# A change to a kernel

A Trainium2 kernel in raw Bass. Each change is traced through the code before it is run; then its result is given, and at the end why.

## The inputs

From the reference program:

~~~python
D_MODEL = 1024
BATCH = 1
SEQ = 256
DEPTH = 1
DEC_BATCH = 1
DEC_SEQ = 512
PAST_LEN = 128
GRID_W = 64
N_MEM = 256
ATT_HEADS = 8
ATT_KV_HEADS = 2
HEAD_DIM = 64
ATT_WIDTH = ATT_HEADS * HEAD_DIM
KV_WIDTH = ATT_KV_HEADS * HEAD_DIM
Q_BLOCK = 128
ROPE_THETA = 10000.0
ROPE_AXIS_DIM = HEAD_DIM // 2
CONV_WIDTH = D_MODEL - ATT_WIDTH
CONV_KSIZE = 31
MIX_WIDTH = ATT_WIDTH + CONV_WIDTH
IN_WIDTH = ATT_WIDTH + 2 * KV_WIDTH + 2 * CONV_WIDTH
MEM_HEADS = 4
MEM_HEAD_DIM = D_MODEL // MEM_HEADS
N_GROUPS = 4
EXPERTS_PER_GROUP = 8
N_EXPERTS = N_GROUPS * EXPERTS_PER_GROUP
TOP_K = 2
D_EXPERT = 256
LN_EPS = 1e-5
RMS_EPS = 1e-6
DEEPNORM_ALPHA = (2.0 * DEPTH) ** 0.25
DEEPNORM_BETA = (8.0 * DEPTH) ** -0.25
kernel_name = 'hybrid_bidir_encoder_gqa_conformer_hmoe'
~~~

The reference program's inputs, by name, type and shape:

~~~text
x_prompt: float32 [1, 256, 1024]
x_sample: float32 [1, 512, 1024]
mem_prompt: float32 [1, 256, 1024]
mem_sample: float32 [1, 256, 1024]
ln_in_g: float32 [1024]
ln_in_b: float32 [1024]
ln_mem_g: float32 [1024]
ln_mem_b: float32 [1024]
w_in: float32 [1, 1024, 1792]
q_norm_g: float32 [1, 64]
k_norm_g: float32 [1, 64]
conv_w: float32 [1, 31, 512]
conv_b: float32 [1, 512]
conv_ln_g: float32 [1, 512]
conv_ln_b: float32 [1, 512]
w_mix_out: float32 [1, 1024, 1024]
ln1_g: float32 [1, 1024]
ln1_b: float32 [1, 1024]
w_cq: float32 [1, 1024, 1024]
w_ck: float32 [1, 1024, 1024]
w_cv: float32 [1, 1024, 1024]
w_co: float32 [1, 1024, 1024]
ln2_g: float32 [1, 1024]
ln2_b: float32 [1, 1024]
w_router_g: float32 [1, 1024, 4]
b_router_g: float32 [1, 4]
w_router_e: float32 [1, 4, 1024, 8]
b_router_e: float32 [1, 4, 8]
w_e_gate: float32 [1, 32, 1024, 256]
w_e_up: float32 [1, 32, 1024, 256]
w_e_down: float32 [1, 32, 256, 1024]
ln3_g: float32 [1, 1024]
ln3_b: float32 [1, 1024]
~~~

## The kernel

This version passes the check below. Parts that the changes do not touch are left out, as marked.

~~~python
from contextlib import ExitStack
import concourse.bass as bass
from concourse import mybir
F32 = mybir.dt.float32
I32 = mybir.dt.int32
U32 = mybir.dt.uint32
ALU = mybir.AluOpType
ACT = mybir.ActivationFunctionType
AX = mybir.AxisListType
P = 128
D = 1024
KC = D // P
SEQS = ((0, 256), (256, 512))
T = sum(n for _, n in SEQS)
NT = T // P
TILES = [(s, i) for s, (t0, n) in enumerate(SEQS) for i in range(t0 // P, (t0 + n) // P)]
HEADS, KV_HEADS, HD = 8, 2, 64
PAIRS = HEADS // KV_HEADS
NQK = HEADS + KV_HEADS
CONV, TAPS = 512, 31
# ... lines 21 to 26 stand in the diff
GROUPS, EPG = 4, 8
NE = GROUPS * EPG
FE = 256
NR = GROUPS + NE
LN_EPS, RMS_EPS = 1e-5, 1e-6
ALPHA = 2.0 ** 0.25
C = P
BLOCKS = T // C
MAX_OVER = (2 * T - 1) // C
PAIRS_OVER = (MAX_OVER + 1) // 2
# ... lines 37 to 41 left out
SLOT = KC * 512
def weight_slabs(w_in, w_mix, w_ck, w_cv, w_cq, w_co):
    return [("a", w_in[:, 768:1280]), ("g", w_in[:, 1280:1792]), ("q", w_in[:, 0:512]), ("kv", w_in[:, 512:768]),
# ... lines 45 to 49 left out
def self_units():
    out, n = [], 0
    for s, (t0, length) in enumerate(SEQS):
# ... lines 53 to 55 left out
                    out.append((n, s, pair + PAIRS * half, i, length))
                n += 1
    return out
def cross_units():
    out, n = [], 0
    for s, (t0, length) in enumerate(SEQS):
        for h in range(MHEADS):
            for i in range(length // P):
                out.append((n, s, h, i, N_MEM))
# ... lines 65 to 75 stand in the diff
    def take(kind, key):
        banks = {"mm": (0, 1, 2, 3), "tr": (4, 5), "pv": (6, 7)}[kind]
        b = banks[turn.get(kind, 0) % len(banks)]
        turn[kind] = turn.get(kind, 0) + 1
        place[key] = (b, used[b])
        used[b] += 1
    for i in range(NT):
        for j in range(2):
            take("tr", ("hT", 0, i, j))
    take("tr", "cpar")
    for c in range(CC):
# ... lines 87 to 95 stand in the diff
                    take("mm", (what, s))
    for i in range(NT):
        take("tr", ("qT", i))
        take("tr", ("kT", i))
    for kind, units in (("s", SELF), ("x", CROSS)):
        if kind == "x":
            for i in range(NT):
                for j in range(2):
                    take("mm", ("mix", i, j))
            for i in range(MT):
                for j in range(2):
                    take("tr", ("hT", 1, i, j))
                for j in range(2):
                    take("tr", ("mT", i, j))
            for c in range(KC):
                take("mm", ("ck", c))
            for i in range(MT):
                for j in range(2):
                    take("mm", ("cv", i, j))
            for i in range(MT, NT):
                for j in range(2):
                    take("tr", ("hT", 1, i, j))
            for c in range(KC):
                for s in range(2):
                    take("mm", ("cq", c, s))
        for u in range(len(units)):
            take("mm", (kind + "S", u))
            take("tr", (kind + "T", u))
        for n in range(units[-1][0] + 1):
            for j in range(1 if kind == "s" else 2):
                take("pv", (kind + "O", n, j))
    for i in range(NT + 1):
        for j in range(2):
            if i < NT:
                take("mm", ("co", i, j))
        for j in range(2):
            if i >= 1:
                take("tr", ("hT", 2, i - 1, j))
    take("pv", "route")
    take("tr", "first")
    for key in ("rank", "count", "base", "list"):
        take("mm", key)
    return place, used
def encoder(nc, x, mem, w_slabs, lnp, rope_cos, rope_sin, q_gain, k_gain, cpar_dram, w_router, b_router,
            w_gate, w_up, w_down, y):
    place, bank_uses = plan_banks()
    slab_names = [n for n, _ in w_slabs]
    h2_dram = nc.dram_tensor("h2_rows", [T, D], F32).ap()
    pair_dram = nc.dram_tensor("pair_rows", [2 * T, D], F32).ap()
    table_dram = nc.dram_tensor("slot_table", [T * NE, 2], I32).ap()
    with ExitStack() as ctx:
        def sb(name, shape, dt=F32):
            return ctx.enter_context(nc.sbuf_tensor(name, shape, dt))
        def sem(name):
            return ctx.enter_context(nc.semaphore(name))
        ps = ctx.enter_context(nc.psum_tensor("ps", [P, 8, 512], F32))
        hres = sb("hres", [P, NT, D])
        hT = sb("hT", [P, KC * T])
        cat = sb("cat", [P, KC * T])
        early = sb("early", [P, 8192])
        scr = sb("scr", [P, 6144])
# ... lines 157 to 159 left out
        hTv = hT[:, :].rearrange("p (k t) -> p k t", k=KC)
        catv = cat[:, :].rearrange("p (k t) -> p k t", k=KC)
        upad = early[:, 0:CC * UW].rearrange("p (c t) -> p c t", c=CC)
        o = CC * UW
        qT = early[:, o:o + PAIRS * T].rearrange("p (c t) -> p c t", c=PAIRS)
        o += PAIRS * T
        kT = early[:, o:o + T]
        o += T
        vtok = early[:, o:o + NT * P].rearrange("p (i c) -> p i c", i=NT)
        assert o + NT * P <= 8192
        kmT = early[:, 0:4096].rearrange("p (k t) -> p k t", k=KC)
        vm = early[:, 4096:8192].rearrange("p (i c) -> p i c", i=MT)
        sig = scr[:, 0:CC * T].rearrange("p (c t) -> p c t", c=CC)
        raw = [a[:, o:o + 640].rearrange("p (h d) -> p h d", h=NQK) for a, o in
               [(scr, CC * T), (scr, CC * T + 640), (cat, 2304)] + [(ring[:, 0, :], 2048 + 640 * n) for n in range(3)]]
        rtmp = [scr[:, CC * T + 1280 + 320 * n:CC * T + 1280 + 320 * (n + 1)].rearrange("p (h d) -> p h d", h=NQK)
# ... lines 176 to 193 stand in the diff
        xT = [hT[:, D * (2 + n):D * (3 + n)].rearrange("p (k t) -> p k t", k=KC) for n in range(2)]
        yo = [hT[:, D * (4 + n):D * (5 + n)] for n in range(2)]
        hid = [memx[:, 256 * n:256 * (n + 1)].rearrange("p (k t) -> p k t", k=2) for n in range(2)]
        act_g = [memx[:, 512 + 256 * n:512 + 256 * (n + 1)].rearrange("p (k t) -> p k t", k=2) for n in range(2)]
        prow = [(cat if n % 2 == 0 else scr)[:, D * (n // 2):D * (n // 2 + 1)] for n in range(2 * NT)]
        hot = [hT[:, 4096 + NT * P * n:4096 + NT * P * (n + 1)].rearrange("p (t r) -> p t r", t=NT) for n in range(2)]
        ident = sb("ident", [P, P])
        ones = sb("ones", [P, P])
        ones_c = sb("ones_c", [P, P])
        before = sb("before", [P, P])
# ... lines 204 to 206 left out
        cpar_in = sb("cpar_in", [TAPS + 3, CONV])
        cpar = sb("cpar", [P, CC, TAPS + 3])
        epsv = sb("epsv", [P, 2])
# ... lines 210 to 219 left out
        wr = sb("wr", [P, KC, NR])
        br = sb("br", [P, NR])[:, :]
        tinit = sb("tinit", [P, T * NE // P * 2], I32)
# ... lines 223 to 230 left out
        rt, at = ring[:, 2, :], [0]
        def rv(*shape):
# ... lines 233 to 235 left out
            a = rt[:, at[0]:at[0] + n]
            at[0] += n
# ... lines 238 to 269 left out
        assert at[0] <= SLOT
        bank_full = [sem(f"bank_full{b}") for b in range(8)]
        bank_free = [sem(f"bank_free{b}") for b in range(8)]
        first_in = sem("first_in")
        slab_in = [sem(f"slab_in{n}") for n in range(3)]
        x_in = [sem(f"x_in{n}") for n in range(NT)]
        mem_in = [sem(f"mem_in{n}") for n in range(2)]
        gb_in, mgb_in, conv_in, small_in, rope_in = sem("gb_in"), sem("mgb_in"), sem("conv_in"), sem("small_in"), sem("rope_in")
        const_pool, const_ready = sem("const_pool"), sem("const_ready")
# ... lines 279 to 287 stand in the diff
        max_ready, inv_ready, prob_ready = sem("max_ready"), sem("inv_ready"), sem("prob_ready")
        h2_stored, route_exp, route_const, route_dve = sem("h2_stored"), sem("route_exp"), sem("route_const"), sem("route_dve")
        table_init, slots_ready, table_done, tab_in = sem("table_init"), sem("slots_ready"), sem("table_done"), sem("tab_in")
        counts_in, ctl_ready = sem("counts_in"), sem("ctl_ready")
        wexp_in = [sem(f"wexp_in{n}") for n in range(NB)]
        rows_in = [sem(f"rows_in{n}") for n in range(NB)]
        rows_out = [sem(f"rows_out{n}") for n in range(2)]
        gidx_ready, sidx_ready, index_seen = sem("gidx_ready"), sem("sidx_ready"), sem("index_seen")
        rowsT_full, rowsT_a, rowsT_d = sem("rowsT_full"), sem("rowsT_a"), sem("rowsT_d")
        gu_full, silu_done, hid_ready, down_full, yo_a, yo_d = (
            sem(n) for n in ("gu_full", "silu_done", "hid_ready", "down_full", "yo_a", "yo_d"))
        hot_ready, tab0_ready = sem("hot_ready"), sem("tab0_ready")
        prow_in = [sem(f"prow_in{n}") for n in range(2 * NT)]
        summed = sem("summed")
        prow_used, y_out, scaled = sem("prow_used"), sem("y_out"), sem("scaled")
        block = ctx.enter_context(nc.Block())
        def full(eng, key):
            b, n = place[key]
            eng.wait_ge(bank_full[b], n + 1)
            return ps[:, b, :]
        def was_read(eng, key):
            b, n = place[key]
            eng.wait_ge(bank_free[b], n + 1)
        def later(n):
            return not isinstance(n, int) or n >= 1
        def free(key):
            return bank_free[place[key][0]]
        slab_last = {"a": ("a", CC - 1, 1), "g": ("g", CC - 1, 1), "q": ("q", NT - 1), "kv": ("kv", NT - 1)}
# ... lines 316 to 327 left out
        def _(sp):
# ... lines 329 to 333 left out
            def chunks(w, in_dram=False):
                return w.rearrange("(k p) c -> p k c", p=P) if in_dram else w.rearrange("p (k c) -> p k c", k=KC)
            def load_slab(n):
                w = w_slabs[n][1]
                if n >= 3:
                    full(sp, slab_last[slab_names[n - 3]])
                dst = ring[:, n % 3, 0:KC * w.shape[1]].rearrange("p (k c) -> p k c", k=KC)
                sp.dma_start(dst, w.rearrange("(k p) c -> p k c", p=P)).then_inc(slab_in[n % 3], 16)
# ... lines 342 to 438 left out
        def pool_coef(pool, n, link):
# ... lines 440 to 446 left out
            nc.gpsimd.tensor_scalar(lnc[:, n % 2, 1:2], mv[:, n % 2, 0:1], lnc[:, n % 2, 0:1], -1.0,
                                    ALU.mult, ALU.mult).then_inc(ln_coef, 1)
        def pool_gain(pool, n):
            if n in SHORT:
                return
            rows, g, _ = ln_rows(n)
            gb_wait(pool, n)
            pool.wait_ge(ln_hat, shared(n))
            nc.gpsimd.tensor_tensor(rows, rows, g, ALU.mult).then_inc(ln_gain, 1)
        def act_hat(act, n):
            if n in SHORT:
                return
            rows, _, _ = ln_rows(n)
            act.wait_ge(ln_coef, n + 1)
            nc.scalar.activation(rows, rows, ACT.Identity, bias=lnc[:, n % 2, 1:2],
                                 scale=lnc[:, n % 2, 0:1]).then_inc(ln_hat, 1)
        def dve_stats(dve, n, link):
            rows, _, _ = ln_rows(n)
# ... lines 465 to 472 left out
        def dve_bias(dve, n, link):
            rows, g, b = ln_rows(n)
            gb_wait(dve, n)
            if n in SHORT:
# ... lines 477 to 479 left out
                nc.vector.scalar_tensor_tensor(out=rows, in0=rows, scalar=lnc[:, n % 2, 0:1], in1=b,
                                               op0=ALU.mult, op1=ALU.add).then_inc(ln_done, 1)
                return
            dve.wait_ge(ln_gain, shared(n))
            nc.vector.tensor_tensor(rows, rows, b, ALU.add).then_inc(ln_done, 1)
        def rotate(eng, e, i, tmp, link):
            pos = i - SEQS[TILES[i][0]][0] // P
            r, rs2 = raw[i], rqk[:, i, :, :]
            eng.wait_ge(rqk_ready, i + 1)
            rs = rs2[:, 1, :].rearrange("p (h a) -> p h a", a=1).to_broadcast([P, NQK, HD])
            link(e.tensor_tensor(r, r, rs, ALU.mult))
            if i >= 4:
                full(eng, ("kT", i - 4))
            out = rot[i % 4]
            qo = out[:, 0:HEADS * HD].rearrange("p (c a d) -> p a c d", c=PAIRS, a=2)
            ko = out[:, HEADS * HD:NQK * HD].rearrange("p (a c d) -> p a c d", a=2, c=1)
            for odd in range(2):
                for n, tabx, h0, h1 in ((0, qtab, 0, HEADS), (1, ktab, HEADS, NQK)):
                    for m in range(2):
                        t = tabx[:, pos, 2 * odd + m:2 * odd + m + 1, :].to_broadcast([P, h1 - h0, 32])
                        last = e.tensor_tensor(tmp[m][:, h0:h1, :], r[:, h0:h1, m:HD:2], t, ALU.mult)
                link(last)
                for a in range(2):
                    last = e.tensor_tensor(qo[:, a, :, odd:HD:2], tmp[0][:, 4 * a:4 * a + 4, :],
                                           tmp[1][:, 4 * a:4 * a + 4, :], ALU.add if odd else ALU.subtract)
                last = e.tensor_tensor(ko[:, :, 0, odd:HD:2], tmp[0][:, HEADS:NQK, :], tmp[1][:, HEADS:NQK, :],
                                       ALU.add if odd else ALU.subtract)
                if odd == 0:
                    link(last)
            last.then_inc(rot_ready[i in ROT_DVE], 1)
        def rotated(eng, i):
            by = (ROT_POOL, ROT_DVE)[i in ROT_DVE]
            eng.wait_ge(rot_ready[i in ROT_DVE], by.index(i) + 1)
        @block.gpsimd
        def _(pool):
            steps = [0]
            def link(ins):
                steps[0] += 1
                ins.then_inc(pool_step, 1)
                pool.wait_ge(pool_step, steps[0])
# ... lines 520 to 523 left out
            g.memset(ones_c[:, :], 1.0 / CONV).then_inc(const_pool, 1)
            g.memset(epsv[:, :], LN_EPS).then_inc(const_pool, 1)
# ... lines 526 to 531 left out
            g.memset(upad, 0.0).then_inc(const_ready, 1)
            g.iota(tvals[:, :, :, 0], pattern=[[P, NT], [0, 2]], base=0, channel_multiplier=1).then_inc(const_pool, 1)
            g.iota(tvals[:, :, :, 1], pattern=[[P, NT], [T, 2]], base=0, channel_multiplier=1).then_inc(const_pool, 1)
            pool.wait_ge(const_pool, 8)
            link(g.iota(tab[:, BLOCKS * NE * 2:], pattern=[[0, 2]], base=BIG, channel_multiplier=0))
            g.iota(tinit[:, :], pattern=[[0, T * NE // P * 2]], base=BIG, channel_multiplier=0).then_inc(const_ready, 1)
            def norms(ns, lag=1):
                for k, n in enumerate(ns):
# ... lines 540 to 545 left out
            pool.wait_ge(rope_in, 64)
            for tabx, gi in ((qtab, 0), (ktab, 1)):
                for m, (src, odd) in enumerate(((cos_raw, 0), (sin_raw, 1), (sin_raw, 0), (cos_raw, 1))):
                    gain = qkg[:, gi:gi + 1, odd:HD:2].to_broadcast([P, 4, 32])
                    link(g.tensor_tensor(tabx[:, :, m, :], src, gain, ALU.mult))
            pool.sem_inc(tabs_ready, 1)
            def factors(i):
                rs2 = rqk[:, i, :, :]
                pool.wait_ge(qkv_raw, i + 1)
                link(g.tensor_scalar(rs2[:, 0, :], ssq[:, i, :], 1.0 / HD, RMS_EPS, ALU.mult, ALU.add))
# ... lines 556 to 581 stand in the diff
                    pool.wait_ge(inv_ready, u0 + u + 1)
                    g.tensor_scalar(prob[u % 4][:, 0:width], prob[u % 4][:, 0:width], rinv[:, u % 4:u % 4 + 1],
                                    None, ALU.mult).then_inc(prob_ready, 1)
            normalise(SELF, 0)
            norms(sorted(LN_1 + LN_M))
            normalise(CROSS, len(SELF))
            for a, st in ((desc, (-1, EPG, EPG)), (eiota, (1, NE, 0)), (thr, (C, BLOCKS - 1, C)),
                          (bcol, (NE, BLOCKS - 1, NE - BLOCKS * NE)), (riota, (1, P, 0))):
                g.iota(a, pattern=[[st[0], st[1]]], base=st[2], channel_multiplier=0,
# ... lines 591 to 595 left out
            for a, row0 in ((tokf, 0), (pairf, T)):
# ... lines 597 to 599 left out
            last_token, last_pair = pool.to_reg(T - 1), pool.to_reg(2 * T - 1)
# ... lines 601 to 624 left out
            full(pool, ("co", NT - 1, 1))
# ... lines 626 to 633 left out
            for k in range(2):
                pool.wait_ge(slots_ready, k + 1)
                for i in range(NT):
                    g.indirect_dma_start(table_dram, bass.IndirectOffsetOnAxis(ap=slots[:, k, i:i + 1], axis=0),
                                         tvals[:, i, k, :], None, bounds_check=T * NE - 1,
# ... lines 639 to 668 left out
        def _(act):
            a = nc.scalar
            def transposed_out(key, dst, n=4):
                bank = full(act, key)
                a.activation(dst, bank[:, 0:n * P].rearrange("p (k t) -> p k t", k=n), ACT.Copy)
            act.wait_ge(const_ready, 1)
            def rows_T(layer, i):
                for j in range(2):
                    key = ("hT", layer, i, j)
                    bank = full(act, key)
                    dst = (catv if layer == 2 else hTv)[:, 4 * j:4 * j + 4, i * P:(i + 1) * P]
                    a.activation(dst, bank.rearrange("p (k t) -> p k t", k=4), ACT.Copy).then_inc(free(key), 1)
            def gate(c, s):
                t0, length = SEQS[s]
                u0 = t0 + PAD + 2 * PAD * s
                bank = full(act, ("a", c, s))
                a.activation(upad[:, c, u0:u0 + length], bank[:, 0:length], ACT.Copy).then_inc(free(("a", c, s)), 1)
                bank = full(act, ("g", c, s))
                a.activation(sig[:, c, t0:t0 + length], bank[:, 0:length], ACT.Sigmoid).then_inc(free(("g", c, s)), 1)
            rows_T(0, 0)
            rows_T(0, 1)
            for n in LN_X[2:]:
                act_hat(act, n)
            gate(0, 0)
            for i in range(2, NT):
                rows_T(0, i)
# ... lines 695 to 723 stand in the diff
                    src = bank.rearrange("p (k t) -> p k t", k=4) if n == 4 else bank[:, 0:P]
                    a.activation(dst, src, ACT.Copy).then_inc(free(key), 1)
            for i in range(NT):
                r = raw[i]
                bank = full(act, ("q", i))
                for h in range(HEADS):
                    a.activation(squares[i % 2][:, h * HD:(h + 1) * HD], bank[:, h * HD:(h + 1) * HD], ACT.Square,
                                 accum_out=ssq[:, i, h:h + 1])
                a.activation(r[:, 0:HEADS, :], bank.rearrange("p (h d) -> p h d", h=HEADS),
                             ACT.Copy).then_inc(free(("q", i)), 1)
                bank = full(act, ("kv", i))
                for h in range(KV_HEADS):
                    a.activation(squares[i % 2][:, (HEADS + h) * HD:(HEADS + h + 1) * HD],
                                 bank[:, h * HD:(h + 1) * HD], ACT.Square,
                                 accum_out=ssq[:, i, HEADS + h:HEADS + h + 1])
# ... lines 739 to 764 stand in the diff
                    s, h = next((s, h) for m, s, h, _, _ in units if m == n)
                    t0, length = SEQS[s]
                    if kind == "s":
                        key, half = ("sO", n, 0), h % 2 * HD
                        full(act, key)
                        b = place[key][0]
                        a.activation(catv[half:half + HD, h // 2, t0:t0 + length],
                                     ps[half:half + HD, b, 0:length], ACT.Copy).then_inc(free(key), 1)
                    else:
                        for j in range(2):
                            key = ("xO", n, j)
                            bank = full(act, key)
                            a.activation(hTv[:, 2 * h + j, t0:t0 + length], bank[:, 0:length],
                                         ACT.Copy).then_inc(free(key), 1)
                for u, (n, s, h, i, width) in enumerate(units):
                    last = u - S_AHEAD - 2
                    if last >= 0 and units[last][0] != units[last + 1][0]:
                        head_out(units[last][0])
                        done.append(units[last][0])
                    act.wait_ge(max_ready, u0 + u + 1)
                    if u >= 4:
                        full(act, (kind + "T", u - 4))
                    key = (kind + "S", u)
                    a.activation(prob[u % 4][:, 0:width], ps[:, place[key][0], 0:width], ACT.Exp,
                                 bias=nmax[:, u % 4:u % 4 + 1],
                                 accum_out=rsum[:, u % 4:u % 4 + 1]).then_inc(free(key), 1)
                for n in range(units[-1][0] + 1):
                    if n not in done:
                        head_out(n)
            exps("s", SELF, 0)
            def mem_T(i):
                for j in range(2):
                    key = ("mT", i, j)
                    bank = full(act, key)
                    a.activation(mT[:, 4 * j:4 * j + 4, i * P:(i + 1) * P], bank.rearrange("p (k t) -> p k t", k=4),
                                 ACT.Copy).then_inc(free(key), 1)
# ... lines 801 to 807 left out
            for c in range(KC):
                bank = full(act, ("ck", c))
                a.activation(kmT[:, c, :], bank, ACT.Copy).then_inc(free(("ck", c)), 1)
            for i in range(MT):
                for j in range(2):
                    bank = full(act, ("cv", i, j))
                    a.activation(vm[:, i, 512 * j:512 * (j + 1)], bank, ACT.Copy).then_inc(free(("cv", i, j)), 1)
            for i in range(MT, NT):
                rows_T(1, i)
            for c in range(KC):
                for s, (t0, length) in enumerate(SEQS):
                    bank = full(act, ("cq", c, s))
                    a.activation(catv[:, c, t0:t0 + length], bank[:, 0:length], ACT.Copy,
                                 scale=MHD ** -0.5).then_inc(free(("cq", c, s)), 1)
# ... lines 822 to 828 left out
            for i in range(NT):
                was_read(act, ("hT", 2, i, 1))
                a.activation(hres[:, i, :], hres[:, i, :], ACT.Copy, scale=ALPHA).then_inc(scaled, 1)
# ... lines 832 to 835 left out
            def block_act_T(j, b):
                act.wait_ge(rowsT_full, j + 1)
                a.activation(xT[b][:, 0:4, :], ps[:, 4, :].rearrange("p (k t) -> p k t", k=4),
                             ACT.Copy).then_inc(rowsT_a, 1)
            def block_act(j, b, uses):
# ... lines 841 to 843 left out
                a.activation(act_g[b], ps[:, b, 0:256].rearrange("p (k t) -> p k t", k=2),
                             ACT.Silu).then_inc(silu_done, 1)
            def block_act_out(j, b, uses):
# ... lines 847 to 849 left out
                a.activation(yo[b][:, 0:512], ps[:, 2 + 4 * b, :], ACT.Copy).then_inc(yo_a, 1)
# ... lines 851 to 872 left out
        def _(dve):
            v = nc.vector
            steps = [0]
            def link(ins):
                steps[0] += 1
                ins.then_inc(dve_step, 1)
                dve.wait_ge(dve_step, steps[0])
            for n in LN_X:
                dve.wait_ge(x_in[n], 16)
                dve_stats(dve, n, link)
                if n in SHORT:
                    dve_bias(dve, n, link)
                elif n - 2 not in SHORT:
# ... lines 886 to 928 stand in the diff
                    was_read(dve, (kind + "S", u))
                    v.reciprocal(rinv[:, u % 4:u % 4 + 1], rsum[:, u % 4:u % 4 + 1]).then_inc(inv_ready, 1)
                def turned(u):
                    n, s, h, i, width = units[u]
                    key = (kind + "T", u)
                    bank = full(dve, key)
                    if n >= 2:
                        full(dve, (kind + "O", n - 2, 0 if kind == "s" else 1))
                    m = width // P
                    v.tensor_copy(PT[n % 2][:, 0:m, i * P:(i + 1) * P],
                                  bank[:, 0:width].rearrange("p (k t) -> p k t", k=m)).then_inc(free(key), 1)
                for u, (n, s, h, i, width) in enumerate(units):
                    bank = full(dve, (kind + "S", u))
                    if u >= 4:
                        was_read(dve, (kind + "S", u - 4))
# ... lines 944 to 953 left out
            def residual(key, i, j):
                bank = full(dve, key)
                rows = hres[:, i, 512 * j:512 * (j + 1)]
                return v.scalar_tensor_tensor(out=rows, in0=rows, scalar=ALPHA, in1=bank, op0=ALU.mult, op1=ALU.add)
            order = sorted(LN_1 + LN_M)
            for k, n in enumerate(order):
                if n in LN_1:
                    i = LN_1.index(n)
                    for j in range(2):
                        residual(("mix", i, j), i, j).then_inc(free(("mix", i, j)), 1)
                        was_read(dve, ("mix", i, j))
# ... lines 965 to 973 left out
            for k, n in enumerate(LN_2):
                if k >= 1:
                    dve_bias(dve, LN_2[k - 1], link)
                for j in range(2):
                    residual(("co", k, j), k, j).then_inc(free(("co", k, j)), 1)
                    was_read(dve, ("co", k, j))
# ... lines 980 to 982 left out
            bank = full(dve, "route")
            v.tensor_tensor(lg, bank[:, 0:NT * NR].rearrange("p (t n) -> p t n", t=NT),
                            br.rearrange("p (a n) -> p a n", a=1).to_broadcast([P, NT, NR]),
                            ALU.add).then_inc(free("route"), 1)
# ... lines 987 to 1008 left out
            v.tensor_tensor(e2, H1, H2, ALU.add).then_inc(route_dve, 1)
# ... lines 1010 to 1031 left out
            v.tensor_scalar(tab0[:, :], first[:, 0:2 * NE], float(BIG), None, ALU.add).then_inc(tab0_ready, 1)
# ... lines 1033 to 1049 left out
            v.tensor_reduce(cnt[0:NE], more[0:NE], AX.X, ALU.add).then_inc(counts_in, 1)
# ... lines 1051 to 1053 left out
            v.tensor_tensor(hitm[0:NE], hitm[0:NE],
                            more[0:NE].rearrange("p (b a) -> p b a", a=1).to_broadcast([NE, BLOCKS - 1, LIST]),
                            ALU.mult).then_inc(counts_in, 1)
# ... lines 1057 to 1074 left out
            def block_dve(j, b, uses):
# ... lines 1076 to 1078 left out
                v.tensor_tensor(hid[b], act_g[b], ps[:, b, 256:512].rearrange("p (k t) -> p k t", k=2),
                                ALU.mult).then_inc(hid_ready, 1)
# ... lines 1081 to 1104 left out
            def add_choice(k, c):
# ... lines 1106 to 1108 left out
                v.scalar_tensor_tensor(out=hres[:, k, :], in0=prow[2 * k + c], scalar=pw[:, c, k:k + 1],
                                       in1=hres[:, k, :], op0=ALU.mult, op1=ALU.add).then_inc(summed, 1)
# ... lines 1111 to 1123 left out
        def _(pe):
            t = nc.tensor
            def claim(key):
                b, n = place[key]
                if n:
                    pe.wait_ge(bank_free[b], n)
                return ps[:, b, :]
            def done(key, last):
                last.then_inc(bank_full[place[key][0]], 1)
            def slab(name):
# ... lines 1134 to 1136 left out
                return ring[:, n % 3, 0:KC * w].rearrange("p (k c) -> p k c", k=KC)
            def product(key, out_of, lhs, rhs):
                bank = claim(key)
                for k in range(KC):
                    last = t.matmul(out_of(bank), lhs(k), rhs(k), start=(k == 0), stop=(k == KC - 1))
                return last
            def rows_T(layer, i, rows, n):
                pe.wait_ge(ln_done, n + 1)
                for j in range(2):
                    key = ("mT", i, j) if layer == "m" else ("hT", layer, i, j)
                    bank = claim(key)
                    for c in range(4):
                        last = t.transpose(bank[:, c * P:(c + 1) * P], rows[:, (4 * j + c) * P:(4 * j + c + 1) * P],
                                           ident[:, :])
                    done(key, last)
            def gates(c, s):
                t0, length = SEQS[s]
                for name, w in (("a", wa), ("g", wg)):
                    last = product((name, c, s), lambda k: k[:, 0:length], lambda k: w[:, k, c * P:(c + 1) * P],
                                   lambda k: hTv[:, k, t0:t0 + length])
                    done((name, c, s), last)
# ... lines 1158 to 1160 left out
            for j in range(2):
                was_read(pe, ("hT", 0, 1, j))
            wa, wg = (ring[:, n, :].rearrange("p (k c) -> p k c", k=KC) for n in range(2))
# ... lines 1164 to 1168 left out
            bank = claim("cpar")
            for c in range(CC):
                last = t.transpose(bank[:, c * (TAPS + 3):(c + 1) * (TAPS + 3)], cpar_in[:, c * P:(c + 1) * P],
                                   ident[0:TAPS + 3, 0:TAPS + 3])
            done("cpar", last)
            for j in range(2):
                was_read(pe, ("hT", 0, NT - 1, j))
            gates(0, 1)
            wa, wg = slab("a"), slab("g")
            for c in range(1, CC):
                for s in range(2):
                    gates(c, s)
            def qk_T(i):
                rotated(pe, i)
                bank = claim(("qT", i))
                for c in range(PAIRS):
                    last = t.transpose(bank[:, c * P:(c + 1) * P], rot[i % 4][:, c * P:(c + 1) * P], ident[:, :])
                done(("qT", i), last)
                bank = claim(("kT", i))
                last = t.transpose(bank[:, 0:P], rot[i % 4][:, PAIRS * P:(PAIRS + 1) * P], ident[:, :])
                done(("kT", i), last)
            wq, wkv = slab("q"), slab("kv")
            for i in range(NT):
                for name, w, n in (("q", wq, 512), ("kv", wkv, 256)):
                    last = product((name, i), lambda k: k[:, 0:n], lambda k: hTv[:, k, i * P:(i + 1) * P],
                                   lambda k: w[:, k, :])
# ... lines 1195 to 1213 stand in the diff
                def scores(u):
                    n, s, h, i, width = units[u]
                    bank = claim((kind + "S", u))
                    t0 = SEQS[s][0] + i * P
                    if kind == "s":
                        half = h // PAIRS * HD
                        last = t.matmul(bank[:, 0:width], qT[half:half + HD, h % PAIRS, t0:t0 + P],
                                        kT[half:half + HD, SEQS[s][0]:SEQS[s][0] + width], start=True, stop=True)
                    else:
                        for j in range(2):
                            last = t.matmul(bank[:, 0:width], catv[:, 2 * h + j, t0:t0 + P],
                                            kmT[:, 2 * h + j, s * N_MEM:(s + 1) * N_MEM], start=(j == 0), stop=(j == 1))
                    done((kind + "S", u), last)
                def turn(u):
                    width = units[u][4]
                    bank = claim((kind + "T", u))
                    pe.wait_ge(prob_ready, u0 + u + 1)
                    for k in range(width // P):
                        last = t.transpose(bank[:, k * P:(k + 1) * P], prob[u % 4][:, k * P:(k + 1) * P], ident[:, :])
                    done((kind + "T", u), last)
                def values(n):
                    us = [u for u in range(len(units)) if units[u][0] == n]
                    _, s, h, _, width = units[us[0]]
                    length = SEQS[s][1]
                    for u in us[-2:]:
                        was_read(pe, (kind + "T", u))
                    for j in range(1 if kind == "s" else 2):
                        key = (kind + "O", n, j)
                        claim(key)
                        b = place[key][0]
                        for k in range(width // P):
                            if kind == "s":
                                half = h % 2 * HD
                                out = ps[half:half + HD, b, 0:length]
                                lhs = vtok[:, SEQS[s][0] // P + k, h // PAIRS * HD:(h // PAIRS + 1) * HD]
# ... lines 1249 to 1253 left out
                        done(key, last)
# ... lines 1255 to 1268 left out
            was_read(pe, ("qT", NT - 1))
            was_read(pe, ("kT", NT - 1))
            was_read(pe, ("kv", NT - 1))
            attention("s", SELF, 0, 0)
            wm = [slab("mix0"), slab("mix1")]
            pe.wait_ge(conv_out, CC)
# ... lines 1275 to 1453 left out
~~~

## The check

Each version is built for the chip and then run in the instruction-level simulator with its race detector on. The run must end, and the outputs must be finite and agree with the reference within bounds. A version can fail by a data race, a semaphore race, a deadlock, NaN or inf, wrong values, a read of memory that it has not written, or a refusal by the build. The simulator fills memory that was never written with NaN and refuses most reads of bytes that still belong to an earlier tile. The race detector takes semaphore waits and drains, with what follows from them, as order. Queue order serves between TensorE's matmuls and transposes, except in the row-tile case below; on another engine it does not order a compute instruction's write after an earlier compute instruction's read, whatever the distance. It also counts as data races, when nothing orders them, two engines on one PSUM bank and 32-partition quadrant, reads included; two matmuls from different row tiles of one tiling mode into one bank and quadrant; and two Pool instructions in which different Q7 cores both read or both write the same 16 partitions, the cores being counted from each operand's start partition. A wait on an engine's compute instruction covers its earlier compute instructions. Most reads of SBUF or PSUM bytes last written under another tensor's name are refused, padding included.

## Change 1, to the kernel above

~~~diff
--- before.py
+++ after.py
@@ -21,6 +21,8 @@
 PAD = TAPS // 2
 CC = CONV // P
 UW = T + 4 * PAD
+AW = UW - 2 * PAD
+CONV_AT = tuple(t0 + 2 * PAD * s for s, (t0, n) in enumerate(SEQS))
 N_MEM = 256
 MT = len(SEQS) * N_MEM // P
 MHEADS, MHD = 4, 256
@@ -65,11 +67,9 @@
             n += 1
     return out
 SELF, CROSS = self_units(), cross_units()
-ROT_POOL, ROT_DVE = (2, 3), (0, 1, 4, 5)
-CONV_AFTER = {"mean": 4, "var": 5}
+ROT_POOL, ROT_DVE = (0, 1, 2, 3), (4, 5)
+CONV_AFTER = {"mean": NT - 1, "var": NT}
 QKT_AFTER = {4: (0, 1), 5: (2, 3)}
-CUTS = (9, 19)
-NTAP = 5
 S_AHEAD = 3
 def plan_banks():
     place, used, turn = {}, [0] * 8, {}
@@ -87,9 +87,10 @@
         for s in range(2):
             take("mm", ("a", c, s))
             take("mm", ("g", c, s))
-    for i in range(NT):
-        take("mm", ("q", i))
-        take("mm", ("kv", i))
+    for i in range(NT + 1):
+        if i < NT:
+            take("mm", ("q", i))
+            take("mm", ("kv", i))
         for what in ("mean", "var"):
             for s in range(2):
                 if i == CONV_AFTER[what]:
@@ -176,18 +177,18 @@
                 for n in range(2)]
         cos_raw = scr[:, CC * T + 2560:CC * T + 2688].rearrange("p (i d) -> p i d", i=4)
         sin_raw = scr[:, CC * T + 2688:CC * T + 2816].rearrange("p (i d) -> p i d", i=4)
-        tap = [cat[:, 1024 + SEQS[0][1] * n:1024 + SEQS[0][1] * (n + 1)] for n in range(NTAP)]
         rtmp_d = [cat[:, 320 * n:320 * (n + 1)].rearrange("p (h d) -> p h d", h=NQK) for n in range(2)]
         squares = [scr[:, CC * T + 1920:CC * T + 2560], memx[:, 1280:1920]]
         rot = [a[:, o:o + 640] for a, o in ((memx, 0), (memx, 640), (cat, 1024), (cat, 1664))]
-        convsq = scr[:, 0:CC * T].rearrange("p (c t) -> p c t", c=CC)
+        convsq = scr[:, 0:CC * AW].rearrange("p (c t) -> p c t", c=CC)
         cstd = scr[:, 0:T]
+        normed = early[:, 0:CC * T].rearrange("p (c t) -> p c t", c=CC)
         PT = [scr[:, 2048 * n:2048 * (n + 1)].rearrange("p (k t) -> p k t", k=4) for n in range(2)]
         prob = [scr[:, 4096 + 512 * n:4096 + 512 * (n + 1)] for n in range(4)]
         mT = scr[:, 0:4096].rearrange("p (k t) -> p k t", k=KC)
         mgb = scr[:, 4096:6144].rearrange("p (a d) -> p a d", a=2)
         mrow = [memx[:, D * n:D * (n + 1)] for n in range(2)]
-        acc = catv[:, CC:2 * CC, :]
+        acc = cat[:, KC * T - CC * AW:KC * T].rearrange("p (c t) -> p c t", c=CC)
         ringf = ring[:, :, :].rearrange("p n c -> p (n c)")
         wexp = [early[:, 0:6144], scr[:, 0:6144], ringf[:, 0:6144], cat[:, 0:6144]]
         xg = [hT[:, D * n:D * (n + 1)] for n in range(2)] + [ringf[:, 6144 + D * n:6144 + D * (n + 1)] for n in range(2)]
@@ -279,9 +280,8 @@
         ln_stats, ln_coef, ln_hat, ln_gain, ln_done = (sem(n) for n in
                                                        ("ln_stats", "ln_coef", "ln_hat", "ln_gain", "ln_done"))
         dve_step, pool_step = sem("dve_step"), sem("pool_step")
-        conv_done = [sem("conv_done_pool"), sem("conv_done_dve")]
+        conv_done = sem("conv_done")
         rqk_ready = sem("rqk_ready")
-        u_ready, taps_ready = sem("u_ready"), sem("taps_ready")
         qkv_raw, rot_ready = sem("qkv_raw"), [sem("rot_pool"), sem("rot_dve")]
         tabs_ready = sem("tabs_ready")
         conv_sq, conv_norm, conv_out = sem("conv_sq"), sem("conv_norm"), sem("conv_out")
@@ -556,26 +556,10 @@
                 link(g.tensor_tensor(rs2[:, 1, :], rs2[:, 0, :], mhalf[:, :], ALU.pow))
                 g.tensor_scalar(rs2[:, 1, 0:HEADS], rs2[:, 1, 0:HEADS], HD ** -0.5, None,
                                 ALU.mult).then_inc(rqk_ready, 1)
-            length = SEQS[0][1]
-            for c in range(CC):
-                was_read(pool, ("a", c, 0))
-                was_read(pool, ("g", c, 0))
-                gated = upad[:, c, PAD:PAD + length]
-                g.tensor_tensor(gated, gated, sig[:, c, 0:length], ALU.mult).then_inc(u_ready, 1)
-                for k in range(1, TAPS):
-                    n = c * (TAPS - 1) + k - 1
-                    pool.wait_ge(taps_ready, c * TAPS + k + 1)
-                    if k > 1:
-                        pool.wait_ge(conv_done[0], n)
-                    g.tensor_tensor(acc[:, c, 0:length], acc[:, c, 0:length], tap[n % NTAP],
-                                    ALU.add).then_inc(conv_done[0], 1)
-                    if c == CC - 1 and k == TAPS - 6:
-                        factors(0)
-                        factors(1)
-            for i in range(2, NT):
+            for i in range(NT):
                 factors(i)
-                if i == 2 or i == 4:
-                    rotate(pool, g, ROT_POOL[i // 2 - 1], rtmp, link)
+                if i in ROT_POOL:
+                    rotate(pool, g, i, rtmp, link)
             def normalise(units, u0):
                 for u in range(len(units)):
                     width = units[u][4]
@@ -695,29 +679,10 @@
             bank = full(act, "cpar")
             a.activation(cpar[:, :, :], bank[:, 0:CC * (TAPS + 3)].rearrange("p (c n) -> p c n", c=CC),
                          ACT.Copy).then_inc(free("cpar"), 1)
-            def taps(c, k0, k1):
-                length = SEQS[0][1]
-                act.wait_ge(u_ready, c + 1)
-                for k in range(k0, k1):
-                    n = c * (TAPS - 1) + k - 1
-                    src = upad[:, c, k:k + length]
-                    if k == 0:
-                        a.activation(acc[:, c, 0:length], src, ACT.Identity, bias=cpar[:, c, TAPS:TAPS + 1],
-                                     scale=cpar[:, c, 0:1]).then_inc(taps_ready, 1)
-                        continue
-                    if n >= NTAP:
-                        act.wait_ge(conv_done[0], n - NTAP + 1)
-                    a.activation(tap[n % NTAP], src, ACT.Copy, scale=cpar[:, c, k:k + 1]).then_inc(taps_ready, 1)
-            was_read(act, "cpar")
-            taps(0, 0, CUTS[0])
             gate(0, 1)
-            for c in range(CC - 1):
-                cuts = CUTS if c else (TAPS // 2, TAPS)
-                taps(c, 0 if c else CUTS[0], cuts[0])
-                gate(c + 1, 0)
-                taps(c, cuts[0], cuts[1])
-                gate(c + 1, 1)
-                taps(c, cuts[1], TAPS)
+            for c in range(1, CC):
+                gate(c, 0)
+                gate(c, 1)
             def qk_T(i):
                 for key, dst, n in ((("qT", i), qT[:, :, i * P:(i + 1) * P], 4), (("kT", i), kT[:, i * P:(i + 1) * P], 1)):
                     bank = full(act, key)
@@ -739,26 +704,22 @@
                 a.activation(r[:, HEADS:NQK, :], bank[:, 0:P].rearrange("p (h d) -> p h d", h=KV_HEADS),
                              ACT.Copy).then_inc(qkv_raw, 1)
                 a.activation(vtok[:, i, :], bank[:, P:2 * P], ACT.Copy).then_inc(free(("kv", i)), 1)
-                if i < 2:
-                    taps(CC - 1, (0, CUTS[0])[i], (CUTS[0], TAPS)[i])
                 for m in QKT_AFTER.get(i, ()):
                     qk_T(m)
-                if i == CONV_AFTER["mean"]:
-                    for s, (t0, length) in enumerate(SEQS):
-                        was_read(act, ("mean", s))
-                        a.activation(convsq[:, :, t0:t0 + length], acc[:, :, t0:t0 + length],
-                                     ACT.Square).then_inc(conv_sq, 1)
-                if i == CONV_AFTER["var"]:
-                    for s, (t0, length) in enumerate(SEQS):
-                        bank = full(act, ("var", s))
-                        a.activation(cstd[:, t0:t0 + length], bank[:, 0:length], ACT.Sqrt,
-                                     bias=epsv[:, 0:1]).then_inc(free(("var", s)), 1)
+            for s, (_, length) in enumerate(SEQS):
+                was_read(act, ("mean", s))
+                at = CONV_AT[s]
+                a.activation(convsq[:, :, at:at + length], acc[:, :, at:at + length], ACT.Square).then_inc(conv_sq, 1)
+            for s, (t0, length) in enumerate(SEQS):
+                bank = full(act, ("var", s))
+                a.activation(cstd[:, t0:t0 + length], bank[:, 0:length], ACT.Sqrt,
+                             bias=epsv[:, 0:1]).then_inc(free(("var", s)), 1)
+            for m in (NT - 2, NT - 1):
+                qk_T(m)
             for c in range(CC):
                 act.wait_ge(conv_norm, c + 1)
-                a.activation(acc[:, c, :], acc[:, c, :], ACT.Silu, bias=cpar[:, c, TAPS + 2:TAPS + 3],
+                a.activation(catv[:, CC + c, :], normed[:, c, :], ACT.Silu, bias=cpar[:, c, TAPS + 2:TAPS + 3],
                              scale=cpar[:, c, TAPS + 1:TAPS + 2]).then_inc(conv_out, 1)
-            for m in (NT - 2, NT - 1):
-                qk_T(m)
             def exps(kind, units, u0):
                 done = []
                 def head_out(n):
@@ -886,43 +847,44 @@
                     dve_bias(dve, n - 2, link)
             for n in LN_X[-2:]:
                 dve_bias(dve, n, link)
-            t0, length = SEQS[1]
-            u0 = t0 + 2 * PAD
             for c in range(CC):
-                was_read(dve, ("a", c, 1))
-                was_read(dve, ("g", c, 1))
-                gated = upad[:, c, u0 + PAD:u0 + PAD + length]
-                link(v.tensor_tensor(gated, gated, sig[:, c, t0:t0 + length], ALU.mult))
+                for s, (t0, length) in enumerate(SEQS):
+                    was_read(dve, ("a", c, s))
+                    was_read(dve, ("g", c, s))
+                    gated = upad[:, c, CONV_AT[s] + PAD:CONV_AT[s] + PAD + length]
+                    link(v.tensor_tensor(gated, gated, sig[:, c, t0:t0 + length], ALU.mult))
                 if c == 0:
                     was_read(dve, "cpar")
-                dst = acc[:, c, t0:t0 + length]
                 for k in range(TAPS):
-                    src = upad[:, c, u0 + k:u0 + k + length]
+                    src = upad[:, c, k:k + AW]
                     if k == 0:
-                        ins = v.tensor_scalar(dst, src, cpar[:, c, 0:1], cpar[:, c, TAPS:TAPS + 1], ALU.mult, ALU.add)
+                        ins = v.tensor_scalar(acc[:, c, :], src, cpar[:, c, 0:1], cpar[:, c, TAPS:TAPS + 1],
+                                              ALU.mult, ALU.add)
                     else:
-                        dve.wait_ge(conv_done[1], c * TAPS + k)
-                        ins = v.scalar_tensor_tensor(out=dst, in0=src, scalar=cpar[:, c, k:k + 1], in1=dst,
-                                                     op0=ALU.mult, op1=ALU.add)
-                    ins.then_inc(conv_done[1], 1)
-            dve.wait_ge(tabs_ready, 1)
-            for i in ROT_DVE[0:2]:
-                rotate(dve, v, i, rtmp_d, link)
-            dve.wait_ge(conv_done[0], CC * (TAPS - 1))
-            dve.wait_ge(conv_done[1], CC * TAPS)
+                        dve.wait_ge(conv_done, c * TAPS + k)
+                        ins = v.scalar_tensor_tensor(out=acc[:, c, :], in0=src, scalar=cpar[:, c, k:k + 1],
+                                                     in1=acc[:, c, :], op0=ALU.mult, op1=ALU.add)
+                    ins.then_inc(conv_done, 1)
+            dve.wait_ge(conv_done, CC * TAPS)
             mean = [full(dve, ("mean", s)) for s in range(2)]
-            for s, (t0, length) in enumerate(SEQS):
+            for s, (_, length) in enumerate(SEQS):
                 for c in range(CC):
-                    last = v.tensor_tensor(acc[:, c, t0:t0 + length], acc[:, c, t0:t0 + length], mean[s][:, 0:length],
+                    at = CONV_AT[s]
+                    last = v.tensor_tensor(acc[:, c, at:at + length], acc[:, c, at:at + length], mean[s][:, 0:length],
                                            ALU.subtract)
                 last.then_inc(free(("mean", s)), 1)
-            for i in ROT_DVE[2:]:
+            dve.wait_ge(tabs_ready, 1)
+            for i in ROT_DVE:
                 rotate(dve, v, i, rtmp_d, link)
             for s in range(2):
                 was_read(dve, ("var", s))
             link(v.reciprocal(cstd, cstd))
             for c in range(CC):
-                v.tensor_tensor(acc[:, c, :], acc[:, c, :], cstd, ALU.mult).then_inc(conv_norm, 1)
+                for s, (t0, length) in enumerate(SEQS):
+                    at = CONV_AT[s]
+                    last = v.tensor_tensor(normed[:, c, t0:t0 + length], acc[:, c, at:at + length],
+                                           cstd[:, t0:t0 + length], ALU.mult)
+                last.then_inc(conv_norm, 1)
             def softmax(kind, units, u0):
                 wide = 4 if kind == "s" else 2
                 def inverse(u):
@@ -1195,19 +1157,20 @@
                     done((name, i), last)
                 for m in QKT_AFTER.get(i, ()):
                     qk_T(m)
-                for what in ("mean", "var"):
-                    if i == CONV_AFTER[what]:
-                        for s, (t0, length) in enumerate(SEQS):
-                            if what == "mean":
-                                pe.wait_ge(conv_done[s], CC * (TAPS - 1 + s))
-                            else:
-                                pe.wait_ge(conv_sq, s + 1)
-                            bank = claim((what, s))
-                            for c in range(CC):
-                                last = t.matmul(bank[:, 0:length], ones_c[:, :],
-                                                (acc if what == "mean" else convsq)[:, c, t0:t0 + length],
-                                                start=(c == 0), stop=(c == CC - 1))
-                            done((what, s), last)
+            def conv_sums(what, rows):
+                for s, (_, length) in enumerate(SEQS):
+                    if what == "mean":
+                        pe.wait_ge(conv_done, CC * TAPS)
+                    else:
+                        pe.wait_ge(conv_sq, s + 1)
+                    bank = claim((what, s))
+                    at = CONV_AT[s]
+                    for c in range(CC):
+                        last = t.matmul(bank[:, 0:length], ones_c[:, :], rows[:, c, at:at + length],
+                                        start=(c == 0), stop=(c == CC - 1))
+                    done((what, s), last)
+            conv_sums("mean", acc)
+            conv_sums("var", convsq)
             for m in (NT - 2, NT - 1):
                 qk_T(m)
             def attention(kind, units, u0, n0):
~~~

### Trace

1. Hunks in order.
- New constants AW = UW - 2·PAD and CONV_AT.
- ROT_POOL (0,1,2,3), ROT_DVE (4,5), CONV_AFTER mean 5 and var 6; CUTS and NTAP go.
- plan_banks: the q/kv loop runs to NT inclusive.
- Buffers: `tap` goes; `convsq` becomes scr[0:CC*AW]; `normed` is new in early; `acc` becomes the tail of cat with row pitch AW.
- Semaphores: conv_done becomes a single one; u_ready and taps_ready go.
- Pool: gating and tap sums go; it makes all factors and rotates 0..3.
- ACT: taps go; gates run plainly; squares, Sqrt and qk_T(4), qk_T(5) follow the loop; Silu reads `normed` and writes catv.
- DVE: gates both sequences, convolves AW wide, subtracts the mean, rotates 4 and 5, writes `normed`.
- PE: mean and var sums move after the loop as conv_sums.

2. Numbers. PAD = 15, T = 768, UW = 828, AW = 798, CONV_AT = (0, 286). Gated data sits at columns 15..270 and 301..812. The last tap, k = 30, reads 30..827, the exact end of a row. Output 286+j at k = 15 reads 301+j, the centre tap. The range 286+512 ends at 798. Columns 256..285 of acc are finite filler that no later matmul reads. The convolution indices agree.

3. Does DVE read written pads? `g.memset(upad, 0.0).then_inc(const_ready, 1)` precedes ACT's `act.wait_ge(const_ready, 1)`, and DVE waits was_read on ACT's gate copies. The pads are therefore written and ordered.

4. Is the tap chain ordered? For c = 0, k = 1 the wait is 1, met only after k = 0. For c = 2, k = 15 the wait is 77. The last, c = 3, k = 30, waits 123, then the total 124 is waited. Each read of acc follows its write. Gating is closed by link.

5. Where does acc lie? KC·T = 6144 and CC·AW = 3192, so acc is cat[2952:6144]. rtmp_d is cat[0:640], rot[2] and rot[3] are cat[1024:2304], raw[2] is cat[2304:2944]. None meets acc. Row starts are 2952, 3750, 4548, 5346.

6. convsq is scr[0:3192], while raw[0] starts at scr 3072. Row 3, sequence 1 covers 2680..3191, so 120 columns overlap raw[0]. Could Pool still be rotating tile 0? ACT ran qk_T(0) at i = 4, where `full(act, key)` follows PE's `rotated(pe, i)`, which follows Pool's last rotation of tile 0. A wait on that instruction covers Pool's earlier ones. The sig bytes beneath were last read by DVE before conv_done 124, ahead of the mean result. Both overlaps are ordered.

7. cstd over convsq: the s = 0 Sqrt writes scr 0..255 after var 0 is full. PE's s = 1 reads of row 0 begin at 286. The s = 1 Sqrt waits for var 1. No unread byte is replaced.

8. normed is early[0:3072], over upad's 0..3311; qT starts at 3312. All upad readers are DVE instructions covered by `dve.wait_ge(conv_done, CC * TAPS)`. The tensor name is the same. This place is sound.

9. Banks and progress. plan takes q5, kv5, mean0, mean1, var0, var1, matching PE. PE's qk_T(2) and qk_T(3) at i = 5 need Pool, whose rotations need qkv_raw from ACT. PE mean waits for 124 from DVE, which depends on gates and cpar. ACT's squares wait on the DVE subtraction, PE var on conv_sq, DVE rotations on rqk_ready and kT 0/1, and ACT's Sqrt on PE var. qk_T(4) and qk_T(5) on ACT need the DVE rotations, which precede DVE's wait on var. No cycle is seen.

10. Rotation 4 writes rot[0] after kT 0 is full, and 5 writes rot[1] after kT 1. raw[3..5] lie in ring slot 0 beyond the 2048 columns of kv; the guard for the slot's next slab is left out, so nothing is concluded.

11. The Silu output. DVE, per channel block c, reads acc[:, c, at:at+length] for both s and increments conv_norm on the last. ACT does `act.wait_ge(conv_norm, c + 1)` and writes `catv[:, CC + c, :]`, with pitch T. Do the two pitches make ACT's write for c reach a later acc row?
- c = 0: ACT writes cat 3072..3839. acc row 1 starts at 3750, so 3750..3839 overlap, being row 1 columns 0..89, all in sequence 0.
- c = 1: ACT writes 3840..4607; acc row 2 starts at 4548, overlap of 60 columns.
- c = 2: ACT writes 4608..5375; acc row 3 starts at 5346, overlap of 30.
- c = 3: 5376..6143, only row 3, already read.

12. Does anything order DVE's c = 1 read of acc[:, 1, 0:256] before ACT's c = 0 write? ACT's wait is conv_norm ≥ 1, the increment of DVE's c = 0 pair only. The preceding ACT waits (var full, qT/kT 4 and 5) reach DVE no later than rotation 5, before the reciprocal. DVE has no wait on ACT inside the normed loop. The Trainium skill's overview page describes the engines as running in parallel, joined only by semaphores. The read and write of cat 3750..3839 are thus unordered; the same holds for c = 1 and c = 2. Previously Silu ran in place on acc[:, c, :] with pitch T, so the per-block wait was enough.

13. Remaining: PT over cstd. DVE's first PT write follows a PE transpose that needs ACT's Exp, issued after ACT waited conv_norm 4. Attention outputs to cat 2952..3071 likewise follow that wait. PE's reads of the convolution half wait conv_out = 4. These are ordered.

14. Ranking: the only fault found is the unordered pair DVE read / ACT write in cat, present on every run for a detector that follows waits. If ACT lands first, row 1 would also take wrong values, but the missing order is met first. No earlier deadlock, build refusal or unwritten read is visible. The forecast is a data race between the normalising multiply and the Silu activation.

Verdict before the run: it fails with a data race (chance of passing: 4 in 100).

### Result

The version failed with a data race.

~~~text
RaceCondition: Single-core race (core 0)
WRITE(cat) without proper synchronization with prior op READ(cat) which is DVE instruction #200, but this WRITE is only synchronized with DVE instructions through #199.
Prior Instruction I-2592 : DVE TensorTensor out=[dt.float32@early_set+768:[[8192, 128], [1, 256]]] in=[dt.float32@cat_set+3750:[[6144, 128], [1, 256]], dt.float32@scr_set:[[6144, 128], [1, 256]]] op=AluOpType.mult 
Current Instruction I-1543 : ACT Activation wait:S[conv_norm]>=1 out=[dt.float32@cat_set+3072:[[6144, 128], [1, 768]]] in=[dt.float32@early_set:[[8192, 128], [1, 768]], dt.float32@cpar_set+33:[[136, 128], [1, 1]], dt.float32@cpar_set+32:[[136, 128], [1, 1]], 0] func=ActivationFunctionType.Silu  update:S[conv_out]++1
~~~

## Trying a fix

Steps 11 and 12 found it: the prior DVE read at `cat_set+3750` is row 1, sequence 0, and ACT's c = 0 write from `cat_set+3072` waits `conv_norm` 1, covering DVE only through #199. ACT needs the next row's count too, capped at CC.

~~~diff
--- before.py
+++ after.py
@@ -718,5 +718,5 @@
                 qk_T(m)
             for c in range(CC):
-                act.wait_ge(conv_norm, c + 1)
+                act.wait_ge(conv_norm, min(c + 2, CC))
                 a.activation(catv[:, CC + c, :], normed[:, c, :], ACT.Silu, bias=cpar[:, c, TAPS + 2:TAPS + 3],
                              scale=cpar[:, c, TAPS + 1:TAPS + 2]).then_inc(conv_out, 1)
~~~

The waits become 2, 3, 4, 4. Each Silu output ends inside acc row c + 1 at the furthest, so every overlapped read is covered. DVE's normalising loop waits on nothing from ACT and reaches 4, so no deadlock arises. `normed` occupies early and is untouched by these writes. The remaining risk is a later fault hidden by this race, likeliest at left-out guards for ring slot 0 or memx, since rotations 4 and 5 now come later. Chance of passing: 86 in 100.

The patched version passed the check.

The pass confirms that the wait was the fault which stopped the run; the patched version was not run on a chip. The patch cures it with slightly more order than the overlaps need: the overlapped columns all belong to sequence 0, while `conv_norm` is raised by the multiply of sequence 1. It gives up the overlap of Silu on block c with DVE's multiplies of block c + 1. A flat wait for CC at the same line would also do, with more order. The forecast's risk at left-out guards was a guess, and no fault showed there.

## Why change 1 failed

The deciding rule comes from the message: a write must be synchronized with the prior read of its bytes, and a semaphore count covers DVE only through the instruction that gives it. Before the change, Silu ran in place on `acc[:, c, :]` at pitch T, so block c's own wait sufficed.

The hazard is real on a chip: the Trainium skill's overview page says that engines run in parallel and unsynced access is a hazard. If ACT's write came first, DVE would read Silu outputs. How often timing allows that was not run.

The trace in hindsight. The forecast was right. Steps 11 and 12 decided it, and the message names exactly that pair. The overlaps of 90, 60 and 30 columns recount correctly (3840 - 3750, 4608 - 4548, 5376 - 5346). Step 10 left the ring slot open because its guard is not printed. The patched version, which differs from the failing one only in the one wait, settles that doubt for the checker, along with the overlaps and the progress argument closed in steps 3 to 9 and 13.

To carry over. When an in-place, block-by-block operation becomes one whose input and output share a buffer at different row pitches, compute which bytes of later input rows each output block covers, and check that some wait orders its write after the reads of those bytes.
